# A change to a kernel

A Trainium2 kernel in Tile. Each change is traced through the code before it is run; then its result is given, and at the end why.

## The inputs

From the reference program:

~~~python
D_MODEL = 1024
BATCH = 1
SEQ = 1024
DEPTH = 1
DEC_BATCH = 8
DEC_SEQ = 1
PAST_LEN = 1024
PAGE_SIZE = 128
HEAD_DIM = 64
NSA_HEADS = 8
NSA_KV_HEADS = 2
NSA_REP = NSA_HEADS // NSA_KV_HEADS
CMP_LEN = 32
CMP_STRIDE = 16
SEL_LEN = 64
SEL_TOPK = 16
WINDOW = 512
Q_BLOCK = 128
ROPE_THETA = 10000.0
GDN_HEADS = 4
GDN_DK = 128
GDN_DV = 128
CONV_W = 4
GDN_CHUNK = 64
NSA_Q_W = NSA_HEADS * HEAD_DIM
NSA_KV_W = NSA_KV_HEADS * HEAD_DIM
GDN_QK_W = GDN_HEADS * GDN_DK
GDN_V_W = GDN_HEADS * GDN_DV
GDN_CONV_CH = 2 * GDN_QK_W + GDN_V_W
MIX_W = NSA_Q_W + GDN_V_W
IN_W = NSA_Q_W + 6 * NSA_KV_W + 3 * NSA_HEADS + GDN_CONV_CH + GDN_V_W + 2 * GDN_HEADS
_FF_RAW = -(-8 * D_MODEL // 3)
D_FF = -(-_FF_RAW // 256) * 256
NEG = -1e30
SEL_BONUS = 1e4
EPS = 1e-6
kernel_name = 'hybrid_nsa_gdn_decode_step'
F32 = jnp.float32
_drawn_inputs = setup_inputs
def setup_inputs(seed: int = 0) -> dict:
    key = jax.random.key(seed)
    ks = jax.random.split(key, 20)
    n_pages = PAST_LEN // PAGE_SIZE
    n_pool = DEC_BATCH * n_pages * 5 // 4
    w_buf = min(WINDOW, PAST_LEN)
    G, dh = NSA_KV_HEADS, HEAD_DIM
    nrm = jax.random.normal
    page_table = jax.random.permutation(ks[0], n_pool)[:DEC_BATCH * n_pages].reshape(DEC_BATCH, n_pages).astype(jnp.int32)
    return {
        'x_prompt': nrm(ks[1], (BATCH, SEQ, D_MODEL), F32),
        'x_sample': nrm(ks[2], (DEC_BATCH, DEC_SEQ, D_MODEL), F32),
        'cache_nsa_kv': nrm(ks[3], (DEPTH, n_pool, PAGE_SIZE, 4, G, dh), F32),
        'cache_nsa_win': nrm(ks[4], (DEPTH, DEC_BATCH, w_buf, 2, G, dh), F32),
        'state_gdn_S': 0.1 * nrm(ks[5], (DEPTH, DEC_BATCH, GDN_HEADS, GDN_DK, GDN_DV), F32),
        'state_gdn_conv': nrm(ks[6], (DEPTH, DEC_BATCH, CONV_W - 1, GDN_CONV_CH), F32),
        'page_table': page_table,
        'norm_mix': 1.0 + 0.02 * nrm(ks[7], (DEPTH, D_MODEL), F32),
        'w_in': nrm(ks[8], (DEPTH, D_MODEL, IN_W), F32) * D_MODEL ** -0.5,
        'nsa_cmp_pe': 0.1 * nrm(ks[9], (DEPTH, 2, CMP_LEN, dh), F32),
        'nsa_cmp_w': nrm(ks[10], (DEPTH, 2, CMP_LEN, dh, dh), F32) * (CMP_LEN * dh) ** -0.5,
        'gdn_conv_w': 0.5 * nrm(ks[11], (DEPTH, CONV_W, GDN_CONV_CH), F32),
        'gdn_a_log': jnp.log(jax.random.uniform(ks[12], (DEPTH, GDN_HEADS), F32, 1.0, 16.0)),
        'gdn_dt_bias': jnp.log(jnp.expm1(jax.random.uniform(ks[13], (DEPTH, GDN_HEADS), F32, 0.001, 0.1))),
        'gdn_norm': 1.0 + 0.02 * nrm(ks[14], (DEPTH, GDN_DV), F32),
        'w_out': nrm(ks[15], (DEPTH, MIX_W, D_MODEL), F32) * MIX_W ** -0.5,
        'norm_ffn': 1.0 + 0.02 * nrm(ks[16], (DEPTH, D_MODEL), F32),
        'w_gate_up': nrm(ks[17], (DEPTH, D_MODEL, 2 * D_FF), F32) * D_MODEL ** -0.5,
        'w_down': nrm(ks[18], (DEPTH, D_FF, D_MODEL), F32) * D_FF ** -0.5,
        'norm_final': 1.0 + 0.02 * nrm(ks[19], (D_MODEL,), F32),
    }
def setup_inputs(seed=0):
    import zlib
    import numpy as np
    out = dict(_drawn_inputs(seed))
    spreads = {}
    factors = {'gdn_norm': 6.652, 'norm_ffn': 4.133, 'norm_final': 2.824}
    for name, (base, spread) in spreads.items():
        noise = np.random.default_rng([zlib.crc32(name.encode()), seed]).standard_normal(out[name].shape)
        drawn = base * np.exp(spread * noise) if base else spread * noise
        out[name] = __import__('jax').numpy.asarray(drawn.astype(out[name].dtype))
    for name, factor in factors.items():
        out[name] = (out[name] * factor).astype(out[name].dtype)
    return out
~~~

## The kernel

This version passes the check below. Parts that the changes do not touch are left out, as marked.

~~~python
from contextlib import ExitStack
from itertools import chain
import numpy as np
import concourse.bass as bass
import concourse.tile as tile
from concourse import mybir
from concourse._compat import with_exitstack
F32 = mybir.dt.float32
F32R = mybir.dt.float32r
BF = mybir.dt.bfloat16
I32 = mybir.dt.int32
AF = mybir.ActivationFunctionType
OP = mybir.AluOpType
AX = mybir.AxisListType
D = 1024
T = 1024
NB = 8
NT = T + NB
CH = 344
FF = 2816
EPS = 1e-6
NEG = -1e30
PSUM = bass.MemoryType.PSUM
DRAM = bass.MemoryType.DRAM
ID, ONE, UIN, GSM, C2S, SEL, IDX, GE = 0, 128, 256, 384, 512, 528, 544, 560
BM, SB, MD, MW, MC, CW = 561, 565, 568, 696, 824, 1336
def _constants():
# ... lines 28 to 44 left out
    for b in range(8):
        end = np.arange(64)[None, :] * 16 + 31
        c[:, MC + 64 * b:MC + 64 * b + 64] = np.where(end > 128 * b + i[:, None], NEG, 0.0)
    inv = (10000.0 ** (-np.arange(32) * 2.0 / 64)).astype(np.float32)
    pos = np.minimum(np.arange(NT), T).astype(np.float32)
    ang = (pos[:, None] * inv[None, :]).astype(np.float64)
    co, si = np.cos(ang).astype(np.float32), np.sin(ang).astype(np.float32)
    rope = np.concatenate([co, co, si, -si], axis=1)
# ... lines 53 to 58 stand in the diff
    mm, tr = nc.tensor.matmul, nc.tensor.transpose
    V, S, G = nc.vector, nc.scalar, nc.gpsimd
    ld, send = nc.sync.dma_start, nc.sync.dma_start
    y_p, y_s, kv_p, win_p, S_p, conv_p, kv_s, win_s, S_s, conv_s = O
    xp = A['x_prompt'][0]
    xs = A['x_sample'].rearrange("b t d -> (b t) d")
    w_in = A['w_in'][0]
# ... lines 66 to 70 left out
    def pool(name, bufs=1, side="left", space=None):
        kw = {"space": space} if space is not None else {"side": side}
        return tc.tile_pool(name=name, bufs=bufs, reuse_waits="tile", **kw)
    dram = ctx.enter_context(tc.tile_pool(name="dram", bufs=1, space=DRAM))
    con = ctx.enter_context(pool("con"))
    q_scr = dram.tile([T, 512], F32, name="q_scr")
    w_scr = dram.tile([512, 256], F32, name="w_scr")
    c_scr = dram.tile([12, 128, T], F32, name="c_scr")
    z_scr = dram.tile([4, 128, T], F32, name="z_scr")
    u_scr = dram.tile([128, 32, 128], F32, name="u_scr")
    k_scr = dram.tile([8, 128, 2560], F32, name="k_scr")
    x_scr = dram.tile([2, 128, 32, 32], F32, name="x_scr")
    x2_scr = dram.tile([8, 128, 4, 128], F32, name="x2_scr")
# ... lines 84 to 90 stand in the diff
        tag = ALIAS.get(tag, tag) if tag not in ps_bufs else tag
        if tag == "g":
            return psg.tile([128, 512], F32, name="g", bufs=2)
        return ps_now[0].tile([128, 512], F32, name=tag, bufs=ps_bufs[tag])
    def psum_phase(p, **bufs):
        ps_now[0] = p
        ps_bufs.clear()
        ps_bufs.update(bufs)
    def schedule(*streams):
        clock = 0.0
        live = [[0.0, None, g] for g in streams]
        while live:
# ... lines 103 to 106 left out
            step = next(x[2], live)
# ... lines 108 to 114 left out
    def split(h, l, src):
        S.copy(h, src)
        V.tensor_tensor(l, src, h.bitcast(F32), op=OP.subtract)
    class Stores(list):
        def __init__(self, dma=None):
            self.dma = dma or send
        def flush(self):
            while self:
                self.dma(*self.pop(0))
        def put(self, dst, src):
            self.append((dst, src))
# ... lines 126 to 144 left out
    be = mp.tile([128, 9, 4], F32, name="be")
# ... lines 146 to 158 left out
        for _ in range(3):
# ... lines 160 to 166 left out
        S.activation(e, e, AF.Exp, scale=-1.0)
        s1, z2, r1 = (pool.tile(shape, F32, name=n) for n in ("sp1", "sp2", "spr"))
        V.tensor_scalar(s1, e, 2.0, None, op0=OP.add)
        V.reciprocal(s1, s1)
        V.tensor_tensor(s1, s1, e, op=OP.mult)
        V.tensor_tensor(z2, s1, s1, op=OP.mult)
# ... lines 173 to 175 left out
        V.scalar_tensor_tensor(r1, r1, 1.0, s1, op0=OP.add, op1=OP.mult)
        V.tensor_scalar(e, x, 0.0, None, op0=OP.max)
        V.scalar_tensor_tensor(r1, r1, 2.0, e, op0=OP.mult, op1=OP.add)
# ... lines 179 to 194 left out
        last = pc.tile([128, 12, 11], F32, name="last", bufs=1)
# ... lines 196 to 230 left out
        wh = pc.tile([128, 8, 128], F32R, name="ch_h")
        wl = pc.tile([128, 8, 128], F32R, name="ch_l")
        raw = pc.tile([128, 8, 128], F32, name="ch_raw")
        ld(raw, w_in[:, col:col + 128].rearrange("(k p) c -> p k c", p=128))
        S.copy(wh, raw)
        G.tensor_tensor(wl, raw, wh.bitcast(F32), op=OP.subtract)
# ... lines 237 to 245 left out
        p1 = left.enter_context(pool("p1", 1, "right"))
# ... lines 247 to 281 left out
        anchor, raws = [None], []
# ... lines 283 to 285 left out
                raw = raws[-1].tile([128, 352], F32, name="wraw", bufs=8 if len(raws) == 1 else 5)
# ... lines 287 to 290 left out
                h = pw.tile([128, 352], F32R, name="wh", bufs=10)
                l = pw.tile([128, 352], F32R, name="wl", bufs=10)
# ... lines 293 to 378 left out
        first = ExitStack()
# ... lines 380 to 439 left out
        V.tensor_scalar(be, be, 1.0, None, op0=OP.add)
# ... lines 441 to 451 left out
        V.tensor_tensor(kgs, pt, gc, op=OP.subtract)
# ... lines 453 to 455 left out
    HB = [128, 4, 128]
    def sumsq(gw, pv, tag):
        sq = gw.tile(HB, F32, name="sq", bufs=1)
        S.activation(sq, pv, AF.Square)
        ss = gw.tile([128, 4], F32, name=tag + "ss")
        V.tensor_reduce(out=ss, in_=sq, op=OP.add, axis=AX.X)
        V.tensor_scalar(ss, ss, EPS, None, op0=OP.add)
# ... lines 463 to 480 left out
        G.affine_select(out=dc, in_=dc, compare_op=OP.is_ge, fill=0.0, base=0,
                        pattern=[[0, 4], [1, 128]], channel_multiplier=-1)
# ... lines 483 to 499 left out
        X = gw.tile([128, 32, 32], F32, name="X", bufs=1)
# ... lines 501 to 534 left out
            def both(lhs, rhs, then):
                for n in range(2):
                    p = four(lambda o, h: mm(o, lhsT=lhs[n][:, h], rhs=rhs[n][:, h], start=True, stop=True))
                    then(n, p)
# ... lines 539 to 543 left out
            Y, XTn, Xn, Z = tiles("Y"), tiles("XTn"), tiles("Xn"), tiles("Z")
# ... lines 545 to 614 left out
        t0 = slice(128 * c, 128 * c + 128)
# ... lines 616 to 621 left out
        ke, kg, kT, aq, qg = (pk[:, n] for n in range(5))
# ... lines 623 to 648 left out
        V.tensor_tensor(aq, p, aq, op=OP.mult)
        G.tensor_tensor(qg, q_, qg, op=OP.mult)
# ... lines 651 to 657 left out
        t0 = slice(128 * c, 128 * c + 128)
        p = four(outp, "tp")
        sq = gw.tile(HB, F32, name="sq", bufs=1)
        S.activation(sq, p, AF.Square)
        os_ = gw.tile([128, 4], F32, name="oss")
        V.tensor_reduce(out=os_, in_=sq, op=OP.add, axis=AX.X)
# ... lines 664 to 678 left out
        for src in range(2):
# ... lines 680 to 689 left out
        for src in range(2):
# ... lines 691 to 703 left out
        for src in range(2):
# ... lines 705 to 745 left out
    def mixers(tail):
        with pool("mid") as mid, pool("psb", space=PSUM) as ps:
            psum_phase(ps, S=3, X=2, O=1)
            rest = front()
            ckt_, cvn_, gsc_ = (mid.tile(sh, F32, name=n) for sh, n in
                                (([128, 9, 64], "ckt"), ([64, 9, 128], "cvn"), ([128, 8, 24], "gsc")))
            V.memset(ckt_[:, :, 63], 0.0)
            sv.update(ckt=ckt_, cvn=cvn_, gsc=gsc_)
            cw, cst = compress_setup(mid)
            def attention_main():
                yield lambda: "gdn" in start and "nat2" in start
                with pool("at", 2) as at:
                    with pool("ac", 1) as tmp:
                        yield from compress_prompt(tmp, cw, cst)
                    with pool("as", 1) as tmp:
                        for g in range(2):
                            start["stack", g] = yield from attention_stacks(at, tmp, g)
                    yield lambda: "nat" in start
                    start.update(free=1)
                    with pool("aq", 2) as aq, pool("aw", 2) as aw:
                        start.update(aq=aq, aw=aw)
                        yield lambda: done["P"] == 17
            start, done = {}, dict(Q=0, A=0, F=0, C=0, P=0, W=0)
# ... lines 769 to 775 stand in the diff
            neg = lg.tile([128, 8, 24], F32, name="neg")
            V.tensor_scalar(neg, gab[:, :8, :24], -1.0, None, op0=OP.mult)
            V.tensor_copy(sv['gsc'].rearrange("p i (g b h) -> p i g h b", g=2, b=3),
                          softplus(lg, neg, [128, 8, 24]).rearrange("p i (g h b) -> p i g h b", g=2, b=3))
        yield from gdn_prepare(start)
        yield from gdn_scan(start)
        start.update(gdn=1)
        yield lambda: "free" in start and done["C"] >= 1
        yield from sample_gdn()
        yield from sample_attention(cw, cst)
        hT = start["hT"] = residual_tiles(tail.enter_context(pool("ht", 1, "right")))
        rn = start["rn"] = tail.enter_context(pool("rn", 1, "right")).tile([128, 9], F32, name="rn")
        with pool("rs", 1, "right") as op:
# ... lines 789 to 799 stand in the diff
            yield lambda: "aq" in start and done["A"] >= u - 1 and done["C"] >= u - 3
            q = load_queries(start["aq"], g, i)
# ... lines 802 to 871 left out
        t0 = slice(128 * i, 128 * i + 128)
        qn = aw.tile([128, 4, 64], F32, name="qn")
# ... lines 874 to 877 left out
        qt = aw.tile([128, 512], F32R, name="qt_a", bufs=3)
        qo = aw.tile([128, 512], F32R, name="qo", bufs=3)
# ... lines 880 to 889 left out
        w0 = 128 * max(0, i - 4)
        return 128 * (i + 1), w0, 128 * (i + 1) - w0
    def score_maxima(aw, st, q, g, i):
        nk, w0, nw_ = window(i)
        md, mw, mc = maskb[:, 0:128], maskb[:, 128:256], maskb[:, 256 + 64 * i:320 + 64 * i]
        qt, qo = q
# ... lines 896 to 952 left out
        V.tensor_tensor(sm, sm, pw.bitcast(F32), op=OP.mult)
        s1, t1, z2, r1 = (aw.tile(sh, F32, name=n) for n in ("s1", "t1", "z2", "r1"))
        V.tensor_scalar(s1, sm, 1.0, None, op0=OP.add)
# ... lines 956 to 958 left out
        V.tensor_tensor(z2, t1, t1, op=OP.mult)
# ... lines 960 to 966 left out
        V.scalar_tensor_tensor(r1, r1, 1.0, t1, op0=OP.add, op1=OP.mult)
# ... lines 968 to 981 left out
        nk, w0, nw_ = window(i)
        md, mw, mc = maskb[:, 0:128], maskb[:, 128:256], maskb[:, 256 + 64 * i:320 + 64 * i]
        qt, qo = q
# ... lines 985 to 988 left out
        O = bank("O")
# ... lines 990 to 993 left out
        late = []
# ... lines 995 to 1016 left out
        t0 = slice(128 * i, 128 * i + 128)
# ... lines 1018 to 1036 left out
        sq = gw.tile([128, 64], F32, name="sg_sq", bufs=1)
        csf = cs[:, 0:8].rearrange("p m b -> p (m b)")
        V.tensor_tensor(sq, csf, csf, op=OP.mult)
# ... lines 1040 to 1050 left out
        V.tensor_tensor(qk, q_, k_, op=OP.mult)
# ... lines 1052 to 1078 left out
        V.tensor_tensor(vn, vn, bt, op=OP.mult)
        V.tensor_tensor(o, pv[:, :, 0], eg, op=OP.mult)
        V.tensor_tensor(qk, qk, vn, op=OP.mult)
        V.tensor_tensor(o, o, qk, op=OP.add)
# ... lines 1083 to 1097 left out
        sq = gw.tile([128, 32], F32, name="sg_sq2", bufs=1)
        of = o.rearrange("p h b -> p (h b)")
        V.tensor_tensor(sq, of, of, op=OP.mult)
# ... lines 1101 to 1105 left out
        V.tensor_tensor(of, of, ro, op=OP.mult)
        S.activation(zs, zs, AF.Silu)
        V.scalar_tensor_tensor(o, o, nw, zs, op0=OP.mult, op1=OP.mult)
# ... lines 1109 to 1116 left out
        G.iota(io, pattern=[[0, 1]], base=0, channel_multiplier=1)
# ... lines 1118 to 1141 left out
        V.tensor_scalar(gt, gt, 1.0, None, op0=OP.add)
# ... lines 1143 to 1162 left out
                ks = sw.tile([128, 1024], F32, name="ks", bufs=4)
# ... lines 1164 to 1191 left out
                kw = sw.tile([128, 512], F32, name="kw", bufs=4)
# ... lines 1193 to 1310 left out
    CUTS = ((0, 384), (384, 384), (768, 264))
# ... lines 1312 to 1315 left out
        at.tiles, at.pool = H, hp
        return at
    def residual(op, hT):
        for t in range(9):
# ... lines 1320 to 1324 left out
            for k4 in range(2):
                p = bank("g")
                pv = p.rearrange("p (k t) -> p k t", k=4)
                for k in range(4):
                    kk = 4 * k4 + k
# ... lines 1330 to 1349 stand in the diff
            out.append((k, h, l))
        return out
# ... lines 1352 to 1358 stand in the diff
        keep = Stores()
        for m in range(8):
            wh, wl = w.pop(0)
            p = bank("g")
            for i, (k, mh, ml) in enumerate(mix):
                for j, (x, y) in enumerate(((wh, mh), (wh, ml), (wl, mh))):
                    mm(p[:, :n], lhsT=x[:, k], rhs=y[:, :n], start=i == 0 and j == 0, stop=i == 7 and j == 2)
                if i % 2 and i < 7:
                    yield 0.96, OGAP
            V.tensor_tensor(hT(m, t0), hT(m, t0), p[:, :n], op=OP.add)
# ... lines 1369 to 1377 stand in the diff
        a0, n0 = CUTS[c]
# ... lines 1379 to 1388 stand in the diff
        v = op.tile([128, 3], F32, name="vo", bufs=1)
        V.memset(v, 1.0)
# ... lines 1391 to 1411 stand in the diff
        def parts(n, src):
            t = B[n]
            for k in (slice(0, 2), slice(2, 4)):
                S.copy(t[0][:, k], src[:, k])
                (G if k.start else V).tensor_tensor(t[1][:, k], src[:, k], t[0][:, k].bitcast(F32), op=OP.subtract)
                yield
        def sub(out, x, y):
# ... lines 1419 to 1434 stand in the diff
    W_GU = A['w_gate_up'][0]
    count = {"raw": 0, "si": 0}
    def ring(gw, kind, first, shape, dtype=F32):
        n = count[kind]
        count[kind] += 1
        return gw.tile(shape, dtype, name=f"q{first + n % 3}")
    def gu_raw(gw, k2, cols, slot=None):
        raw = gw.tile([128, 4, 256], F32, name=f"q{slot}") if slot else ring(gw, "raw", 7, [128, 4, 256])
        n = 256 // len(cols)
        for x, o in enumerate(cols):
            i = ld(raw[:, :, n * x:n * x + n], W_GU[512 * k2:512 * k2 + 512, o:o + n].rearrange("(k p) c -> p k c", p=128))
        return raw, i
    def wsplit(dst, src, eng=None):
# ... lines 1448 to 1479 stand in the diff
        for k2 in range(2):
            raw, i = gu_raw(gw, k2, (o,))
            r.append(raw)
        if u % 2 and u // 2 < NB:
            with tc.issue_after(i.ins):
                ld(win_s[u // 2, 0:511], win_c[u // 2, 1:512])
        return r
    WS, WL = (V, V), (V, G)
    def both(x, y):
        for _ in zip(x, y):
            yield
        yield from y
    def run(plan, n):
        for x in range(n):
# ... lines 1494 to 1524 stand in the diff
            tag, b = ORDER[n]
            new = (tag, q) not in banks
            if new:
                banks[tag, q] = bank(tag)
            p = banks[tag, q][:, :258]
            bh, bl = B[b]
            for k in range(nk):
                c = slice(128 * k, 128 * k + 128)
                for j, (x, y) in enumerate(((0, bh), (0, bl), (1, bh))):
                    mm(p, lhsT=w[n][:, x, c], rhs=y[:, k, 258 * q:258 * q + 258], start=new and k == 0 and j == 0,
                       stop=k == nk - 1 and j == 2, skip_group_check=True)
            yield q, n, p
            next(prep, None)
    SERIAL = [(q, n) for q in range(2) for n in range(7)]
    PAIRED = [(q, n) for n in range(7) for q in range(2)]
# ... lines 1540 to 1587 left out
    def combo(pools, b, x, shape, dtype=F32R):
        name = SLOT[b]
        return pools[name[0] == "T"].tile(shape, dtype, name=name + "hl"[x])
    def group_raw(gw, g):
        r = [gw.tile([128, NT], F32, name=f"q{x}") for x in range(4)]
        for x in range(4):
            ld(r[x], g_scr[1 + 4 * g + x])
        return r
    POOLED = ()
    def group_build(pools, r, g, C, spare=None):
        n1, n2 = slice(0, HN), slice(HN, NT)
        plan = {}
        def loc(x, t):
            return [r[x + k][:, t] for k in range(2)]
        b11, b12, b21, b22 = loc(0, n1), loc(0, n2), loc(2, n1), loc(2, n2)
        def part(step, b, src):
            def hi():
                c = combo(pools, b, g % 2, [128, 2, 2, HN])
                C[b] = c[:, 0], c[:, 1]
                for k in range(2):
                    S.copy(c[:, 0, k], src[k])
            def lo():
                for k in range(2):
                    (G if k and b in POOLED and g else V).tensor_tensor(
                        C[b][1][:, k], src[k], C[b][0][:, k].bitcast(F32), op=OP.subtract)
            plan.setdefault(step, []).append(hi)
            plan.setdefault(step + (1 if spare is not None else 3), []).append(lo)
        def sub(step, o, a, b, eng=G):
            def f():
                for k in range(2):
                    eng.tensor_tensor(o[k], a[k], b[k], op=OP.subtract)
            plan.setdefault(step, []).append(f)
        if spare is not None:
# ... lines 1621 to 1625 left out
            sub(8, b11, b22, t1, V)
            part(9, "T2", b11)
            part(10, (1, 0), b21)
            sub(11, b21, b21, b11)
            part(11, "T1", t1)
# ... lines 1631 to 1648 stand in the diff
        g, m = v // 4, v % 4
        ld(raw, A['w_down'][0, 128 + 512 * g:640 + 512 * g, 256 * m:256 * m + 256].rearrange("(k p) c -> p k c", p=128))
# ... lines 1651 to 1666 stand in the diff
        ld(gf, _ap(A['norm_final'], 0, [[0, 128], [1, D]]))
        for x, j in enumerate((0, 21)):
            for dst, b, src in ((gs, ((0, 0), "T3")[x], g_scr[j]),
                                (wd, ("T2", (1, 0))[x], A['w_down'][0, 128 * j:128 * j + 128])):
                n = src.shape[-1]
                raw = gw.tile([128, n], F32, name=f"q{2 * x + (dst is wd)}")
                ld(raw, src)
                t = combo(pools, b, 1, [128, 2, n])
                S.copy(t[:, 0], raw)
                G.tensor_tensor(t[:, 1], raw, t[:, 0].bitcast(F32), op=OP.subtract)
                dst.append((t[:, 0], t[:, 1]))
                yield
        yield gs, wd, gf
    def last_down(fw, pools, acc, gs, wd, gf):
        for t in (8, 0, 1, 2, 3, 4, 5, 6, 7):
            c0 = 128 * t if t < 8 else NT - 128
            y = combo(pools, ("T4", (1, 1))[t % 2], 1, [128, D], F32)
            p = ps_now[0].tile([128, 1024], F32, name="Y", bufs=3)
# ... lines 1685 to 1695 left out
            V.tensor_scalar(ss, ss, 1.0 / D, EPS, op0=OP.mult, op1=OP.add)
            rs = rsqrt(fw, ss, [128, 1], "y")
            V.scalar_tensor_tensor(y, p, rs, gf, op0=OP.mult, op1=OP.mult)
            if t < 8:
                ld(y_p[0, c0:c0 + 128], y)
# ... lines 1701 to 1743 stand in the diff
            keep = Stores()
            raws = pair_raw(gw, 1)
            C = [{} for _ in range(5)]
            for u in range(20):
                if u < 19:
                    w_next, a = unit_weights(gw, hT.pool, u + 1, raws)
                    prep = pair_weights(w_next, *a)
                    if u < 18:
                        raws = pair_raw(gw, u + 2)
                else:
# ... lines 1754 to 1757 left out
                    prep = both(pair_weights(w_next, *a[0]), group_build(pools, gr, 0, C[0], spare))
                if u % 2 == 0:
                    sis = gate_pair(gw, B, w, prep)
                else:
                    up_pair(tw, B, w, prep, sis, 1 + u // 2 * 2, keep)
                for _ in prep:
# ... lines 1764 to 1802 stand in the diff
            last_down(gw, pools, acc, *[x for x in last if x][0])
_INS = ['x_prompt', 'x_sample', 'cache_nsa_kv', 'cache_nsa_win', 'state_gdn_S', 'state_gdn_conv', 'page_table',
        'norm_mix', 'w_in', 'nsa_cmp_pe', 'nsa_cmp_w', 'gdn_conv_w', 'gdn_a_log', 'gdn_dt_bias', 'gdn_norm',
        'w_out', 'norm_ffn', 'w_gate_up', 'w_down', 'norm_final']
_OUTS = [(1, 1024, 1024), (8, 1, 1024), (1, 1, 1024, 4, 2, 64), (1, 1, 512, 2, 2, 64), (1, 1, 4, 128, 128),
         (1, 1, 3, 1536), (1, 8, 1, 4, 2, 64), (1, 8, 512, 2, 2, 64), (1, 8, 4, 128, 128), (1, 8, 3, 1536)]
def kernel(**inputs):
# ... lines 1810 to 1812 left out
    arrays, args = {}, {}
# ... lines 1814 to 1816 left out
    for name, a in data.items():
        arrays[f"in_{name}_dram"] = a
        args[name] = nc.dram_tensor(f"in_{name}_dram", a.shape, mybir.dt.from_np(a.dtype), kind="ExternalInput").ap()
# ... lines 1820 to 1824 left out
~~~

## The check

Each version is built for the chip and then run in the instruction-level simulator with its race detector on. The run must end, and the outputs must be finite and agree with the reference within bounds. A version can fail by a data race, a semaphore race, a deadlock, NaN or inf, wrong values, a read of memory that it has not written, or a refusal by the build. The simulator fills memory that was never written with NaN and refuses most reads of bytes that still belong to an earlier tile. Tile gives a tile its slot at its first write; tiles of one tag take their slots in the order in which the code first writes them, while other ready work may be reordered; a deadlock over slots is found when the kernel is built.

## Change 1, to the kernel above

~~~diff
--- before.py
+++ after.py
@@ -53,6 +53,16 @@
     return c, rope
 def _ap(a, off, pat):
     return bass.AP(tensor=a.tensor, offset=a.offset + off, ap=[list(p) for p in pat])
+class InOrder:
+    def __init__(self, tc, engine):
+        self.tc, self.engine = tc, engine
+    def __getattr__(self, name):
+        op = getattr(self.engine, name)
+        def issue(*args, **kw):
+            i = op(*args, **kw)
+            self.tc.keep_in_program_order(i)
+            return i
+        return issue
 @with_exitstack
 def hybrid_step(ctx, tc, A, O, phases=9, mix=None):
     nc = tc.nc
@@ -84,7 +94,8 @@
     h_scr = dram.tile([8, 128, NT], F32, name="h_scr")
     g_scr = dram.tile([22, 128, NT], F32, name="g_scr")
     m_scr = dram.tile([D, NT], F32, name="m_scr") if mix is None else mix
-    psg = ctx.enter_context(tc.tile_pool(name="psg", bufs=2, space=PSUM))
+    psg_stack = ctx.enter_context(ExitStack())
+    psg = psg_stack.enter_context(tc.tile_pool(name="psg", bufs=2, space=PSUM))
     ps_now, ps_bufs = [None], {}
     ALIAS = {"mm": "X", "tp": "S", "gd": "g"}
     def bank(tag="mm"):
@@ -753,6 +764,12 @@
             sv.update(ckt=ckt_, cvn=cvn_, gsc=gsc_)
             cw, cst = compress_setup(mid)
             def attention_main():
+                nonlocal S, V, G, mm, tr
+                S = InOrder(tc, S)
+                V = InOrder(tc, V)
+                G = InOrder(tc, G)
+                t_ = InOrder(tc, nc.tensor)
+                mm, tr = t_.matmul, t_.transpose
                 yield lambda: "gdn" in start and "nat2" in start
                 with pool("at", 2) as at:
                     with pool("ac", 1) as tmp:
@@ -769,7 +786,7 @@
             schedule(rest(start), attention_main(), small_streams(cw, cst, start, done, tail), attention_post(start, done),
                      attention_queries(start, done), attention_offsets(start, done), attention_maxima(start, done),
                      attention_values(start, done))
-        return start["hT"], start["rn"], start["oq"], start["op"]
+        return start["hT"], start["rn"], start["oq"], start["op"], start["last"]
     def small_streams(cw, cst, start, done, tail):
         yield lambda: "k" in start
         with pool("lg", 1, "left") as lg:
@@ -789,11 +806,13 @@
             yield from residual(op, hT)
         op = start["op"] = tail.enter_context(ExitStack())
         op = start["oq"] = start["op"].enter_context(pool("oq", 1, "right"))
-        for c in range(3):
+        for c in range(2):
             last = max(u for u, (i, g) in enumerate(UNITS) if i < 3 * c + 3)
             yield from out_proj(op, hT, c, lambda: done["W"] > last)
-            if c < 2:
-                norm_stats(op, hT, rn, c)
+            for _ in norm_stats(op, hT, rn, c):
+                pass
+        start["last"] = ([out_weights(op, m) for m in range(2)], out_mix(op, 2, (4, 5, 6, 7)),
+                         [out_raw(op, m) for m in (2, 3)])
     UNITS = [(i, g) for i in (2,1,0,5,4,3,7,6) for g in range(2)]
     def attention_queries(start, done):
         for u, (i, g) in enumerate(UNITS):
@@ -1330,20 +1349,30 @@
                     tr(pv[:, k, :n].bitcast(F32R), x[:n, 128 * kk:128 * kk + 128], identr[:n, :n])
                 S.copy(hT.tiles[k4][:, :, c0:c0 + n], pv[:, :, :n])
                 yield 0.25, 0.5
-    def out_weights(op, c, m):
-        raw = op.tile([128, 8, 128], F32, name="woraw", bufs=2)
+    def out_raw(op, m, gw=None, slot=None):
+        raw = gw.tile([128, 8, 128], F32, name=f"q{slot}") if slot else op.tile([128, 8, 128], F32, name="woraw", bufs=2)
         ld(raw, A['w_out'][0, :, 128 * m:128 * m + 128].rearrange("(k p) c -> p k c", p=128))
-        wh = op.tile([128, 8, 128], F32R, name="woh", bufs=2)
-        wl = op.tile([128, 8, 128], F32R, name="wol", bufs=2)
+        return raw
+    def out_weights(op, m, raw=None, gw=None, slots=None, eng=None):
+        raw = out_raw(op, m) if raw is None else raw
+        if slots:
+            wh, wl = (gw.tile([128, 8, 128], F32R, name=f"q{x}") for x in slots)
+        else:
+            wh = op.tile([128, 8, 128], F32R, name="woh", bufs=2)
+            wl = op.tile([128, 8, 128], F32R, name="wol", bufs=2)
         S.copy(wh, raw)
-        (G if c < 2 else V).tensor_tensor(wl, raw, wh.bitcast(F32), op=OP.subtract)
+        (eng or G).tensor_tensor(wl, raw, wh.bitcast(F32), op=OP.subtract)
         return wh, wl
+    def mix_raw(op, c, k, name="mraw"):
+        a, n = CUTS[c]
+        raw = op.tile([128, 384], F32, name=name, bufs=2)
+        ld(raw[:, :n], m_scr[128 * k:128 * k + 128, a:a + n])
+        return raw
     def out_mix(op, c, ks):
-        a, n = CUTS[c]
+        n = CUTS[c][1]
         out = []
         for k in ks:
-            raw = op.tile([128, 384], F32, name="mraw", bufs=2)
-            ld(raw[:, :n], m_scr[128 * k:128 * k + 128, a:a + n])
+            raw = mix_raw(op, c, k)
             h = op.tile([128, 384], F32R, name="mh", bufs=8)
             l = op.tile([128, 384], F32R, name="ml", bufs=8)
             split(h[:, :n], l[:, :n], raw[:, :n])
@@ -1352,7 +1381,7 @@
     def out_proj(op, hT, c, ready):
         a, n = CUTS[c]
         t0 = slice(a, a + n)
-        w = [out_weights(op, c, m) for m in range(2)]
+        w = [out_weights(op, m) for m in range(2)]
         mix = out_mix(op, c, (4, 5, 6, 7))
         yield ready
         mix += out_mix(op, c, (0, 1, 2, 3))
@@ -1369,9 +1398,14 @@
             keep.flush()
             keep.put(h_scr[m][:, t0], hT(m, t0))
             if m < 6:
-                w.append(out_weights(op, c, m + 2))
+                w.append(out_weights(op, m + 2))
             yield 0.96, OGAP
         keep.flush()
+    def out_part(p, w, mix, ks, n):
+        for i in ks:
+            k, mh, ml = mix[i]
+            for j, (x, y) in enumerate(((0, mh), (0, ml), (1, mh))):
+                mm(p, lhsT=w[x][:, k], rhs=y[:, :n], start=i == 0 and j == 0, stop=i == 7 and j == 2)
     def pieces(c):
         return [(x, a, min(128, CUTS[c][1] - a)) for x, a in enumerate(range(0, CUTS[c][1], 128))]
     def norm_stats(op, hT, r, c):
@@ -1379,10 +1413,16 @@
         t0 = slice(a0, a0 + n0)
         acc = op.tile([128, 384], F32, name="sqo", bufs=2)
         S.activation(acc[:, :n0], hT(0, t0), AF.Square)
-        for m in range(1, 8):
-            sq = op.tile([128, 384], F32, name="mraw", bufs=2)
-            S.activation(sq[:, :n0], hT(m, t0), AF.Square)
-            (V if m % 2 or c == 2 else G).tensor_tensor(acc[:, :n0], acc[:, :n0], sq[:, :n0], op=OP.add)
+        yield
+        sq = []
+        for m in range(1, 9):
+            if m < 8:
+                sq.append(op.tile([128, 384], F32, name="mraw", bufs=2))
+                S.activation(sq[-1][:, :n0], hT(m, t0), AF.Square)
+            if m > 1:
+                (V if m % 2 == 0 or c == 2 else G).tensor_tensor(acc[:, :n0], acc[:, :n0], sq[m - 2][:, :n0], op=OP.add)
+            if m < 8:
+                yield
         p = bank("g")
         for x, a, n in pieces(c):
             mm(p[:n, x:x + 1], lhsT=acc[:, a:a + n], rhs=ones[:, 0:1], start=True, stop=True)
@@ -1391,21 +1431,29 @@
         for x, a, n in pieces(c):
             V.tensor_scalar(v[:n, x:x + 1], p[:n, x:x + 1], 1.0 / D, EPS, op0=OP.mult, op1=OP.add)
         V.tensor_copy(r[:, 3 * c:3 * c + 3], rsqrt(op, v, [128, 3], "f"))
+        yield
     HN = NT // 2
     def norm_ffn(op, hT, r, B, gff, c):
         a0, n0 = CUTS[c]
-        p = ps_now[0].tile([128, 1024], F32, name="Y", bufs=2)
+        p = bank("Y")
         for x, a, n in pieces(c):
             mm(p[:, a:a + n], lhsT=bc(r[:n, 3 * c + x:3 * c + x + 1], 128), rhs=ident[:n, :n], start=True, stop=True)
-        for m in range(8):
-            h = hT(m, slice(a0, a0 + n0))
-            V.scalar_tensor_tensor(h, h, gff[:, m:m + 1], p[:, :n0], op0=OP.mult, op1=OP.mult)
-            for nh in range(2):
-                a, b = max(a0, HN * nh), min(a0 + n0, HN * nh + HN)
-                if a < b:
-                    hi, lo = (t[:, m % 4, a - HN * nh:b - HN * nh] for t in B[m // 4, nh])
-                    S.copy(hi, hT(m, slice(a, b)))
-                    (G if m % 2 else V).tensor_tensor(lo, hT(m, slice(a, b)), hi.bitcast(F32), op=OP.subtract)
+        yield
+        low = []
+        for m in range(9):
+            late, low = low, []
+            if m < 8:
+                h = hT(m, slice(a0, a0 + n0))
+                V.scalar_tensor_tensor(h, h, gff[:, m:m + 1], p[:, :n0], op0=OP.mult, op1=OP.mult)
+                for nh in range(2):
+                    a, b = max(a0, HN * nh), min(a0 + n0, HN * nh + HN)
+                    if a < b:
+                        hi, lo = (t[:, m % 4, a - HN * nh:b - HN * nh] for t in B[m // 4, nh])
+                        S.copy(hi, hT(m, slice(a, b)))
+                        low.append((lo, hT(m, slice(a, b)), hi.bitcast(F32)))
+            for x in late:
+                (V if m % 2 and c == 2 else G).tensor_tensor(*x, op=OP.subtract)
+            yield
     def token_sums(hT, B, hp, tw):
         ha, hb = hT.tiles
         n1, n2 = slice(0, HN), slice(HN, NT)
@@ -1419,16 +1467,17 @@
             V.tensor_tensor(out, x, y, op=OP.subtract)
         for n in ("T3", "T2", "T1"):
             B[n] = [tw.tile([128, 4, HN], F32R, name=n + x) for x in "hl"]
-        sub(ha[:, :, n1], ha[:, :, n2], ha[:, :, n1])
-        yield
-        sub(ha[:, :, n2], hb[:, :, n2], ha[:, :, n2])
-        yield
+        def both(out, x, y):
+            for k in (slice(0, 2), slice(2, 4)):
+                sub(out[:, k], x[:, k], y[:, k])
+                yield
+        yield from both(ha[:, :, n1], ha[:, :, n2], ha[:, :, n1])
+        yield from both(ha[:, :, n2], hb[:, :, n2], ha[:, :, n2])
         yield from parts("T3", ha[:, :, n2])
-        sub(hb[:, :, n2], hb[:, :, n2], ha[:, :, n1])
-        yield
+        yield from both(hb[:, :, n2], hb[:, :, n2], ha[:, :, n1])
         yield from parts("T2", hb[:, :, n2])
         yield from parts("T1", ha[:, :, n1])
-        sub(hb[:, :, n1], hb[:, :, n1], hb[:, :, n2])
+        yield from both(hb[:, :, n1], hb[:, :, n1], hb[:, :, n2])
         yield "end"
         B["T4"] = [hp.tile([128, 4, HN], F32R, name=f"b01{x}") for x in "hl"]
         yield from parts("T4", hb[:, :, n1])
@@ -1448,32 +1497,33 @@
         h, l = (dst[:, x].rearrange("p (k c) -> p k c", c=128) for x in range(2))
         S.copy(h, src)
         (eng or V).tensor_tensor(l, src, h.bitcast(F32), op=OP.subtract)
-    def pair_tiles(gw, ht, u):
+    def pair_tiles(gw, ht, u, slots=range(7)):
         if u % 2 == 0:
-            return [gw.tile([128, 2, 512], F32R, name=f"q{x}") for x in range(7)]
+            return [gw.tile([128, 2, 512], F32R, name=f"q{x}") for x in slots]
         a = ht.tile([128, 4, 2, 512], F32R, name="hTa")
         b = ht.tile([128, 3, 2, 512], F32R, name="hTb")
         return [a[:, x] for x in range(4)] + [b[:, x] for x in range(3)]
-    def plain_weights(gw, j, dst):
-        for k2 in range(2):
-            raw, _ = gu_raw(gw, k2, (128 * j, FF + 128 * j), 7 + k2)
+    def plain_weights(gw, j, dst, slots, eng=None):
+        raws = [gu_raw(gw, k2, (128 * j, FF + 128 * j), slots[k2])[0] for k2 in range(2)]
+        for k2, raw in enumerate(raws):
             for x in range(2):
-                wsplit(dst[2 * x + k2], raw[:, :, 128 * x:128 * x + 128])
-        return dst
+                yield
+                wsplit(dst[2 * x + k2], raw[:, :, 128 * x:128 * x + 128], eng)
     PIECES = ((0, 258), (258, 258), (516, 252), (768, 264))
-    def plain_piece(gw, B, w, si, q):
+    def plain_piece(gw, B, w, si, q, between):
         a, n = PIECES[q]
         nh = a // HN
         t0 = slice(a - HN * nh, a - HN * nh + n)
-        ps = []
         for x in range(2):
             p = bank()
             dense(p[:, :n], lambda k: w[2 * x + k // 4][:, 0, 128 * (k % 4):128 * (k % 4) + 128],
                   lambda k: w[2 * x + k // 4][:, 1, 128 * (k % 4):128 * (k % 4) + 128],
                   lambda k: B[k // 4, nh][0][:, k % 4, t0], lambda k: B[k // 4, nh][1][:, k % 4, t0], 8)
-            ps.append(p)
-        S.activation(si[:, a:a + n], ps[0][:, :n], AF.Silu)
-        V.tensor_tensor(si[:, a:a + n], si[:, a:a + n], ps[1][:, :n], op=OP.mult)
+            if x == 0:
+                S.activation(si[:, a:a + n], p[:, :n], AF.Silu)
+            else:
+                V.tensor_tensor(si[:, a:a + n], si[:, a:a + n], p[:, :n], op=OP.mult)
+            between()
     def pair_raw(gw, u):
         o = FF * (u % 2) + 128 * (1 + 2 * (u // 2))
         r = []
@@ -1494,31 +1544,35 @@
             for f in plan.get(x, ()):
                 f()
             yield
-    def parts(plan, step, dst, src, eng, lag=1):
-        plan.setdefault(step, []).append(lambda: S.copy(dst[0], src))
+    def parts(plan, step, dst, src, eng, lag=2):
+        plan.setdefault(step, []).append(lambda: S.copy(dst()[0], src))
         plan.setdefault(step + lag, []).append(
-            lambda: eng.tensor_tensor(dst[1], src, dst[0].bitcast(F32), op=OP.subtract))
+            lambda: eng.tensor_tensor(dst()[1], src, dst()[0].bitcast(F32), op=OP.subtract))
     def pair_weights(w, a11, a12, a21, a22):
         plan = {}
         def part(step, n, src, eng):
-            parts(plan, step, [w[n][:, x].rearrange("p (k c) -> p k c", c=128) for x in range(2)], src, eng)
+            def dst():
+                return [w[n][:, x].rearrange("p (k c) -> p k c", c=128) for x in range(2)]
+            parts(plan, step, dst, src, eng)
         def add(step, eng, out, x, y, op):
             plan.setdefault(step, []).append(lambda: eng.tensor_tensor(out, x, y, op=op))
         part(0, 0, a11, V)
-        add(1, WS[0], a11, a11, a21, OP.subtract)
-        part(2, 1, a11, V)
-        add(3, WS[1], a11, a22, a11, OP.subtract)
+        add(3, V, a11, a11, a21, OP.subtract)
         part(3, 3, a12, V)
-        part(4, 2, a11, V)
+        part(4, 1, a11, V)
         add(5, G, a21, a21, a22, OP.add)
-        add(6, G, a12, a12, a11, OP.subtract)
-        part(7, 4, a21, V)
-        part(8, 5, a22, WL[0])
-        part(9, 6, a12, WL[1])
-        return run(plan, 14)
+        part(6, 5, a22, V)
+        add(7, V, a11, a22, a11, OP.subtract)
+        part(8, 2, a11, V)
+        add(9, G, a12, a12, a11, OP.subtract)
+        part(9, 4, a21, V)
+        part(12, 6, a12, G)
+        return run(plan, 15)
+    def pair_blocks(raws):
+        return [r[:, :, 128 * x:128 * x + 128] for x in range(2) for r in raws]
     def unit_weights(gw, ht, u, raws):
-        return pair_tiles(gw, ht, u), [r[:, :, 128 * x:128 * x + 128] for x in range(2) for r in raws]
-    ORDER = ("X", (0, 0)), ("V", "T3"), ("X", "T2"), ("g", (1, 0)), ("X", "T1"), ("V", "T4"), ("X", (1, 1))
+        return pair_tiles(gw, ht, u), pair_blocks(raws)
+    ORDER = ("X", (0, 0)), ("V", "T3"), ("X", "T2"), ("Y", (1, 0)), ("X", "T1"), ("V", "T4"), ("X", (1, 1))
     def pair_products(B, w, nk, prep, order):
         banks = {}
         for q, n in order:
@@ -1631,18 +1685,17 @@
             part(12, "T4", b21)
             part(13, (1, 1), b22)
             return run(plan, 15)
-        e = 4
         part(0, (0, 0), b11)
-        sub(e, b11, b12, b11)
-        part(e, (1, 0), b21)
-        sub(2 * e, b12, b22, b12)
-        part(3 * e, "T3", b12)
-        part(3 * e, "T1", b11)
-        sub(4 * e, b12, b22, b11)
-        part(5 * e, "T2", b12)
-        part(6 * e, (1, 1), b22)
-        sub(6 * e, b21, b21, b12)
-        part(7 * e + 2, "T4", b21)
+        part(1, (1, 0), b21)
+        part(2, (1, 1), b22)
+        sub(4, b11, b12, b11)
+        sub(8, b12, b22, b12)
+        sub(12, b22, b22, b11)
+        sub(16, b21, b21, b22)
+        part(14, "T1", b11)
+        part(18, "T3", b12)
+        part(22, "T2", b22)
+        part(28, "T4", b21)
         return run(plan, 36)
     def down_raw(gw, v):
         raw = gw.tile([128, 4, 256], F32, name=f"q{9 - v % 2}")
@@ -1651,16 +1704,31 @@
         return [raw[:, 2 * k:2 * k + 2, 128 * x:128 * x + 128] for x in range(2) for k in range(2)]
     def down_tiles(gw, tw, v):
         t = [(tw if x == 13 else gw).tile([128, 2, 2, 256], F32R, name=f"q{x}")
-             for x in ((10, 11, 12, 13) if v % 2 else (4, 5, 6, 7))]
+             for x in ((13, 11, 12, 10) if v % 2 else (4, 5, 6, 7))]
         return [t[n // 2][:, n % 2] for n in range(7)]
     def down_pair(C, w, acc, m, prep, first):
-        for q, n, p in pair_products(C, w, 2, prep, PAIRED):
+        banks = {}
+        for n, (tag, b) in enumerate(ORDER):
+            new = tag not in banks
+            if new:
+                banks[tag] = ps_now[0].tile([128, 2, 512], F32, name="Z", bufs=4)
+            p = banks[tag][:, :, :258]
+            bh, bl = C[b]
+            for q in range(2):
+                for k in range(2):
+                    c = slice(128 * k, 128 * k + 128)
+                    for j, (x, y) in enumerate(((0, bh), (0, bl), (1, bh))):
+                        mm(p[:, q], lhsT=w[n][:, x, c], rhs=y[:, k, 258 * q:258 * q + 258],
+                           start=new and k == 0 and j == 0, stop=k == 1 and j == 2, skip_group_check=True)
+                if not q:
+                    next(prep, None)
             m1, h = ((0, 0), (1, 1), (1, 0), (0, 0), (1, 1), (1, 0), (0, 1))[n]
-            a = acc(m + m1, slice(HN * h + 258 * q, HN * h + 258 * q + 258))
+            a = acc(m + m1, slice(HN * h, HN * h + HN)).rearrange("p (q n) -> p q n", q=2)
             if first and n in (0, 1, 2, 6):
                 S.copy(a, p)
             else:
                 V.tensor_tensor(a, a, p, op=OP.add)
+            next(prep, None)
     def last_weights(gw, pools):
         gs, wd = [], []
         gf = combo(pools, "T1", 1, [128, D], F32)
@@ -1701,43 +1769,118 @@
             else:
                 ld(y_s[:, 0], y[120:128])
     tail = ExitStack()
-    hT, rn, oq, op_stack = mixers(tail)
+    hT, rn, oq, op_stack, last_out = mixers(tail)
     mix_stack.close()
+    RES = {(0, 1): 0, (1, 1): 1, (2, 1): 3, (3, 0): 2}
+    RES_OF = (0, 1, 3, 2)
     with tail, pool("hn") as hp, pool("gw") as gw:
         gff = gw.tile([128, 8], F32, name="gff")
         ld(gff, _ap(A['norm_ffn'], 0, [[1, 128], [128, 8]]))
         B = {(k, n): [hp.tile([128, 4, HN], F32R, name=f"b{k}{n}{x}") for x in "hl"] for k in range(2) for n in range(2)}
         with pool("psc", space=PSUM) as ps:
-            psum_phase(ps, mm=2)
-            for c in range(2):
-                norm_ffn(oq, hT, rn, B, gff, c)
-            w0 = plain_weights(gw, 0, [gw.tile([128, 2, 512], F32R, name=f"q{x}") for x in range(4)])
+            psum_phase(ps, mm=4, Y=2)
+            S, V, G = InOrder(tc, S), InOrder(tc, V), InOrder(tc, G)
+            op = oq
+            wo, mix, wraw = last_out
+            wraw.append(out_raw(op, 4, gw, 12))
+            w0 = [gw.tile([128, 2, 512], F32R, name=f"q{x}") for x in range(4)]
+            p0 = plain_weights(gw, 0, w0, (8, 7))
+            next(p0)
+            n2 = CUTS[2][1]
+            cut = slice(CUTS[2][0], NT)
+            norm = [norm_ffn(op, hT, rn, B, gff, c) for c in range(3)]
+            raws = [mix_raw(op, 2, k, ("mraw", "sqo")[k // 2]) for k in range(4)]
+            next(norm[0])
+            banks = []
+            NE = 5
+            for m in range(NE):
+                if m > 1:
+                    wo.append(out_weights(op, m, wraw[m - 2], gw, ((4, 5), (6, 9), (10, 11))[m - 2], (V, G)[m % 2]))
+                banks.append(bank("g" if m % 3 == 2 else "mm")[:, :n2])
+                out_part(banks[m], wo[m], mix, range(4), n2)
+            def mixes(ks):
+                for k in ks:
+                    h = op.tile([128, 384], F32R, name="mh", bufs=8)
+                    l = op.tile([128, 384], F32R, name="ml", bufs=8)
+                    split(h[:, :n2], l[:, :n2], raws[k][:, :n2])
+                    mix.append((k, h, l))
+            for x in range(3):
+                next(norm[0])
+            mixes((0, 1))
+            next(norm[0])
+            mixes((2, 3))
+            for _ in norm[0]:
+                pass
+            next(norm[1])
+            stats = norm_stats(op, hT, rn, 2)
+            keep = Stores()
+            for m in range(8):
+                if m >= NE:
+                    banks.append(bank("g" if m % 3 == 2 else "mm")[:, :n2])
+                out_part(banks[m], wo[m], mix, range(4, 8) if m < NE else range(8), n2)
+                V.tensor_tensor(hT(m, cut), hT(m, cut), banks[m], op=OP.add)
+                keep.flush()
+                keep.put(h_scr[m][:, cut], hT(m, cut))
+                next(stats)
+                if m < 2:
+                    wo.append(out_weights(op, m + 5, eng=(V, G)[m]))
+                elif m == 2:
+                    wo.append(out_weights(op, 7, None, gw, (4, 5), G))
+                next(norm[1], None)
+                if m > 2:
+                    next(p0, None)
+            keep.flush()
+            for x in norm[0], norm[1], p0:
+                for _ in x:
+                    pass
             s0, s1 = (ring(gw, "si", 10, [128, NT]) for _ in range(2))
-            plain_piece(gw, B, w0, s0, 0)
-            w1 = plain_weights(gw, 21, [gw.tile([128, 2, 512], F32R, name=f"q{x}") for x in (4, 5, 6, 9)])
-            plain_piece(gw, B, w0, s0, 1)
-            norm_stats(oq, hT, rn, 2)
-            norm_ffn(oq, hT, rn, B, gff, 2)
-            op_stack.close()
-            tw = tail.enter_context(pool("tw", 1, "right"))
-            sums = token_sums(hT, B, hp, tw)
-            plain_piece(gw, B, w1, s1, 0)
-            plain_piece(gw, B, w1, s1, 1)
-            next(sums)
-            next(sums)
-            for x in (2, 3):
-                for w, si in ((w0, s0), (w1, s1)):
-                    plain_piece(gw, B, w, si, x)
-                    for _ in range(3):
-                        if next(sums, "end") == "end":
-                            break
+            w1 = [gw.tile([128, 2, 512], F32R, name=f"q{x}") for x in (4, 5, 6, 9)]
+            p1 = plain_weights(gw, 21, w1, (7, 8))
+            todo, pools = [], [hp]
+            def last_norm():
+                next(stats)
+                yield
+                yield from p1
+                next(norm[2])
+                yield
+                yield from norm[2]
+                op_stack.close()
+                pools.append(tail.enter_context(pool("tw", 1, "right")))
+                todo.append(token_sums(hT, B, hp, pools[1]))
+            early = last_norm()
+            def before():
+                for _ in range(3):
+                    next(early, None)
+            def after():
+                for _ in range(2):
+                    if todo and next(todo[0], "end") == "end":
+                        todo.clear()
+            plain_piece(gw, B, w0, s0, 0, lambda: next(early))
+            plain_piece(gw, B, w0, s0, 1, before)
+            plain_piece(gw, B, w0, s0, 2, before)
+            for _ in early:
+                pass
+            sums, tw = todo[0], pools[1]
+            for x in range(3):
+                plain_piece(gw, B, w1, s1, x, after)
+            raws = pair_raw(gw, 0)
+            plain_piece(gw, B, w0, s0, 3, after)
+            w, a = pair_tiles(gw, None, 0, range(4)), pair_blocks(raws)
+            first = pair_weights(w, *a)
+            def ahead():
+                for _ in range(3):
+                    next(first)
+                after()
+            plain_piece(gw, B, w1, s1, 3, ahead)
             ld(g_scr[0], s0)
             ld(g_scr[21], s1)
+        psg_stack.close()
         with pool("psd", space=PSUM) as ps:
-            psum_phase(ps, X=4, V=2)
-            pools = (hp, tw)
-            w, a = unit_weights(gw, hT.pool, 0, pair_raw(gw, 0))
-            for _ in pair_weights(w, *a):
+            psum_phase(ps, X=4, V=2, Y=2)
+            for t in 'Y':
+                bank(t)
+            w += pair_tiles(gw, None, 0, range(4, 7))
+            for _ in first:
                 next(sums, None)
             for _ in sums:
                 pass
@@ -1764,39 +1907,41 @@
                     pass
                 w = w_next
             keep.flush()
+        with pool("psf", space=PSUM) as ps:
+            psum_phase(ps)
             acc = residual_tiles(hT.pool)
-            ld(acc.tiles[0][:, 2:4], h_scr[2:4].rearrange("m p n -> p m n"))
-            ld(acc.tiles[1], h_scr[4:8].rearrange("m p n -> p m n"))
-            res = combo(pools, (1, 1), 1, [128, 2, NT], F32)
-            ld(res, h_scr[0:2].rearrange("m p n -> p m n"))
             a = a[1]
             last = []
             for v in range(20):
                 g, i = v // 4, v % 4
-                if i == 0:
-                    if g < 4:
-                        build = group_build(pools, group_raw(gw, g + 1), g + 1, C[g + 1])
-                    else:
-                        build = last_weights(gw, pools)
                 wp = iter(())
                 if v < 19:
                     w_next = down_tiles(gw, tw, v + 1)
                     wp = pair_weights(w_next, *a)
                     if v < 18:
                         a = down_raw(gw, v + 2)
+                if i == 0:
+                    if g < 4:
+                        res = combo(pools, "T4", (g + 1) % 2, [128, 2, NT], F32)
+                        ld(res, h_scr[2 * RES_OF[g]:2 * RES_OF[g] + 2].rearrange("m p n -> p m n"))
+                        build = group_build(pools, group_raw(gw, g + 1), g + 1, C[g + 1])
+                    else:
+                        build = last_weights(gw, pools)
                 def steps():
                     for n in range(14):
                         next(wp, None)
                         if i or n > 11:
                             last.append(next(build, None))
                         yield
-                down_pair(C[g], w, acc, 2 * i, steps(), v == 0)
+                down_pair(C[g], w, acc, 2 * i, steps(), g == 0)
                 for _ in wp:
                     pass
                 if i == 3:
                     last += list(build)
-                if v == 0:
-                    G.tensor_tensor(acc.tiles[0][:, 0:2], acc.tiles[0][:, 0:2], res, op=OP.add)
+                if (g, i) in RES:
+                    for m in range(2):
+                        a_, r_ = acc(2 * RES[g, i] + m, slice(0, NT)), res[:, m]
+                        G.tensor_tensor(a_, a_, r_, op=OP.add)
                 w = w_next
         with pool("pse", space=PSUM) as ps:
             psum_phase(ps)
~~~

### Trace

1. Hunks in order.
- a. New class `InOrder`: each issued instruction is passed to `tc.keep_in_program_order`.
- b. `psg` (tag "g", 2 banks) moves into `psg_stack`, closed before "psd".
- c. `attention_main` wraps S, V, G, mm, tr.
- d. `mixers` returns `start["last"]`; `small_streams` projects c=0,1 only and prefetches woh/wol, mh/ml (k=4..7) and two "woraw" for c=2.
- e. `out_raw`, `out_weights`: optional gw slots q4..q6 and q9..q12; `mix_raw` and `out_part` are new.
- f. `norm_stats`, `norm_ffn`, `token_sums`, `plain_weights` become finer generators; `norm_ffn` uses `bank("Y")`, one bank.
- g. `pair_weights` has a new plan of 15 steps with lag 2; ORDER "g" becomes "Y".
- h. `group_build` is reordered; `down_tiles` slots are permuted; `down_pair` uses "Z" [128,2,512], bufs=4.
- i. Tail: psc mm=4,Y=2; psd X=4,V=2,Y=2; psf Z; the residual is added through RES.

2. PSUM banks. psc: g 2 + mm 4 + Y 2 = 8. psd after `psg_stack.close()`: 4+2+2 = 8. psf: 4 tiles × 2 banks = 8. `norm_ffn` writes `p[:, a:a+n]` up to column 384 of 512. `for t in 'Y': bank(t)` makes a tile that is never written, so it takes no slot. The Trainium skill does not say whether the builder accepts that.

3. Bank use in the c=2 projection. m=0,1,3,4 take "mm" (4 slots) and m=2 takes "g". Do m=6,7 block? They need the mm tiles of m=0,1, which are released by the `V.tensor_tensor` adds traced earlier. m=5 takes the second "g". The stats bank "g" comes after the add of m=2. For Y, norm[0] and norm[1] take the two slots, and norm[2] starts only after norm[0] has been drained. Each group starts at i=0,j=0 and stops at i=7,j=2 in a bank of its own.

4. Tags "mraw" and "sqo" (bufs=2). `raws` k=0,1 use mraw and k=2,3 use sqo; the c=1 acc and sq readers are all traced earlier. `mixes` reads them before the first `next(stats)` writes a new sqo. In `norm_stats`, trip m=3 writes sq[2] into sq[0]'s slot, whose add was traced at m=2. sq holds hT(1..7), and `sq[m-2]` for m=2..8 covers all seven. There are 8 calls of `next(stats)`: the first squares hT(0), and call m squares hT(m) just after the add of m. The ninth call, in `last_norm`, finishes the generator. mh has 8 slots for 4+4 tiles.

5. w_out weights. `wraw` = [2,3 in woraw; 4 in q12], and index m−2 matches. At second-loop m=0, `out_weights(op,5)` loads woraw (raw 2 already split) and writes woh in wo[0]'s slot after `out_part` of m=0. m=1 does the same for wo[6]. At m=2, wo[7] takes q4/q5 after wo[2]'s last matmul. wo[m] is therefore at index m. A woraw for 7 waits on raw 5's split, which is traced earlier.

6. gw single-slot tags. `p0` loads q8 and q7 on its first `next`, and its four splits run at m=3..6. s0 is q10, first written in `plain_piece` after wo[4] (q10/q11) is consumed at m=4. s1 is q11. w1 (q4,5,6,9) is split after m=7. Its raws q7,q8 follow p0's splits. `pair_raw(gw,0)` takes ring q7,q8 after p1 is drained.

7. `early`, counted by hand. Call 1 runs the stats and call 2 loads the p1 raws. Piece 1 makes six calls: three splits, then the fourth split plus the norm[2] matmul, then norm m=0,1. Piece 2 reads B[.,1] columns 0..252, which are tokens 516..768, written by norm[1] (384..768, drained). norm[2] writes columns 252..516, which piece 3 reads only after `for _ in early`. `token_sums` starts after norm[2], so its in-place subs see normalised hT, and the h_scr stores were flushed earlier.

8. T4 reuses tags b01h/b01l in hp, while B[0,1] is still read by pieces 2 and 3. Could T4 be traced too early? The yields before "end" number 2+2+2+2+2+2+2 = 14, so "end" is the 15th. `after` runs 6 times for w1 pieces 0..2 (12 calls), then twice for the w0 piece 3. The first gives calls 13 and 14; the second returns "end" and clears `todo`. `B["T4"]` is created only in psd, after the last plain piece. T4's first write also needs B[0,1] released: ORDER reads (0,0), (1,0) and (1,1), never (0,1).

9. `first`. Tiles q0..q3 are created after w0's last piece. `ahead` runs steps 0..5, which touch w[0], w[3] and w[1] only. Step 6 needs w[5] and runs after `w +=` extends the same list in place; `dst()` is lazy. q4..q6 follow w1's last piece.

10. The `pair_weights` plan with lag 2:
- w0 hi at 0, lo at 2, before a11 −= a21 at 3.
- w3 from a12 at 3/5, with a12 changed at 9.
- w1 at 4/6, with a11 changed at 7.
- a21 += a22 at 5, after its read at 3.
- w5 = a22; w2 at 8/10; w4 at 9/11; w6 at 12/14, and 14 < 15.

The values equal the old plan's. Step 14 is drained by `for _ in wp`, or by the equivalent loop over `prep`.

11. `group_build` without spare (lo lag 3). (0,0) lo is at 3 and b11 changes at 4. (1,0) lo at 4 comes before the change at 16, and (1,1) lo at 5 before the change at 12. T1 = b12−b11, T3 = b22−b12 (step 8, old b22), T2 = b22−T1, T4 = b21−T2. T4 lo is at 31 < 36. These match the old values.

12. The residual tile `res` uses the T4 slot of parity (g+1)%2. That slot last held C[g−1]["T4"], read by group g−1's matmuls, which are traced earlier. For g=0 it is B["T4"]'s "l" tile, if SLOT maps it there; SLOT is among the left-out lines. `res` is read at i=1 (g=0,1,2) or at i=0 (g=3). The build advances 2 steps in i=0 and 14 per later i, so step 28 falls in i=2, after the read. The pairs are: g0 rows 0,1 to acc 0,1; g1 rows 2,3 to acc 2,3; g2 RES_OF 3 and RES 3, rows 6,7; g3 rows 4,5 to acc 4,5. Every add follows the g=0 `S.copy` of those rows, at v=0,1,2,3. G works on SBUF operands only.

13. `down_pair`. With `first`, the copies at n=0,1,2,6 cover (0,0), (1,1), (1,0) and (0,1), each before its adds. Every matmul stays within one bank, and `start` is set per q-bank. Three Z tiles are used per call against 4 slots. Reads spanning two banks keep partitions in dim 0. On the hardware the mid-group read is allowed when synchronised, as the Trainium skill page "PSUM — Partial Sum Buffer" states. There are 14 `next(prep)` calls, matching `steps()`. acc is first written by the copies, in tags hTa/hTb, after the last gate/up unit.

14. `down_tiles` for odd v puts w0,w1 in q13 and w6 in q10. The raws q8,q9 hold v+1 and v+2. At v, `down_raw(v+2)` takes q(9−v%2), whose earlier raw v was consumed during v−1. The first tiles for v=0 and the use of `spare` lie in left-out lines. The build's `combo` writes in i=0 go to the other parity, used by g−1.

15. Program order. InOrder pins engines to trace order, so a slot wait on a later-traced reader would deadlock. Steps 3 to 14 found none. mm and tr stay wrapped from `attention_main` onward. The SBUF total cannot be formed from the printed lines.

16. Weighing. No fault was found in the printed lines. The riskiest access is the T4 write over b01, closed by `todo.clear()` on "end". Next comes `res` in the T4 slot, closed by step 28 following its read. The remaining risk lies in slot order under InOrder in the left-out mixer code and in the unwritten Y tile. The forecast is a pass.

Verdict before the run: it passes the check (chance of passing: 66 in 100).

### Result

The version deadlocked.

~~~text
DeadlockException: Deadlock detected!
Tile qo_6051 (needed by I-6052, InstMemset from kernel.py::62) is waiting for a slot of tag 'qo' (without tag= or offset=, a tile's tag is its name) of pool 'aq' (bufs=3); all of that tag's slots are held by qo_5826, qo_5841, qo_5926.
Tile qn_7078 (needed by I-7079, InstDMACopy from kernel.py::893) is waiting for a slot of tag 'qn' (without tag= or offset=, a tile's tag is its name) of pool 'aq' (bufs=2); all of that tag's slots are held by qn_6299, qn_6673.
Tile qt_a_6050 (needed by I-6099, InstTensorCopy from kernel.py::62) is waiting for a slot of tag 'qt_a' (without tag= or offset=, a tile's tag is its name) of pool 'aq' (bufs=3); all of that tag's slots are held by qt_a_5825, qt_a_5840, qt_a_5925.
Tile S_6159 (needed by I-6160, InstMatmult from kernel.py::62) is waiting for a slot of tag 'S' (without tag= or offset=, a tile's tag is its name) of pool 'psb' (bufs=3); all of that tag's slots are held by S_6094, S_6101, S_6128.
If the tiles on a line above must be live at the same time, raise bufs= for their tag or give some of them another tag.
  line 1966, in kernel: with tile.TileContext(nc) as tc:
~~~

## Trying a fix

The memset of `qo_6051` and the copy into `qt_a_6050` want a fourth slot; the three of each tag are held. `attention_queries` waits only for `done["A"] >= u - 1 and done["C"] >= u - 3`, so unit 3 may be traced at C=0, with units 0, 1 and 2 still owing their values pass, which reads `qt, qo = q`. The wrappers in `attention_main` pin S, V, G and the matmuls to that order, so the work that would free a slot is queued behind the blocked write. `S_6159`, and likely `qn_7078`, are stuck behind it. One repair is to let freeing work overtake the write, as before. Tightening the one gate would leave the other interleaved streams pinned too; the pinning of the final projection and FFN has its own line under "psc".

~~~diff
--- before.py
+++ after.py
@@ -765,10 +765,4 @@
             cw, cst = compress_setup(mid)
             def attention_main():
-                nonlocal S, V, G, mm, tr
-                S = InOrder(tc, S)
-                V = InOrder(tc, V)
-                G = InOrder(tc, G)
-                t_ = InOrder(tc, nc.tensor)
-                mm, tr = t_.matmul, t_.transpose
                 yield lambda: "gdn" in start and "nat2" in start
                 with pool("at", 2) as at:
~~~

The mixer streams regain the freedom with which the kernel above passed, so the write of `qo_6051` no longer blocks its engine. S, V and G are still pinned from "psc" on, once; matmuls there become free, but tags keep their first-write order and the printed trace order frees each slot in time. No space or bank count changes. The risk is a fault in the rewritten tail, or in its left-out lines, that this deadlock hid. Chance of passing: 84 in 100.

The patched version passed the check.

The run confirms that deleting the wrap block clears the deadlock; the patched version was not run on a chip. The patch cures the fault and gives up pinning in the mixer streams and of matmuls in the tail. "waits only for" is too narrow: the gate also asks `"aq" in start`. That units 0 to 2 still owe their values pass rests on left-out increments. That `S_6159` is stuck behind the blocked write is inferred, since the message names no reader that a held slot waits for. The patch removes all the wraps at once, so the run does not show which pinned engine closed the cycle. No other printed place needs mending.

## Why change 1 failed

The deciding rule comes from the message and the code: a first write needs a free slot, and a pinned engine cannot pass an instruction that waits for one. The gate and `bufs=3` also stand in the passing kernel. There Tile could hold the write back and run the later readers first, and that freedom was the protection that the wraps took away.

On a chip. The build stops while the instructions are being ordered, so no program exists and nothing reaches a chip.

The trace in hindsight. Step 15 named the right danger, "a slot wait on a later-traced reader would deadlock", though such a wait deadlocks only where the reader is itself held behind the blocked write. It then closed the matter with "Steps 3 to 14 found none". The slot checks in those steps covered the output projection and the tail, never the attention streams. Hunk c was listed in step 1 and never traced, although `nonlocal` pins all eight scheduled streams, whose code had relied on free reordering.

Step 16 put this risk in "the left-out mixer code". The gate `done["C"] >= u - 3` and `name="qo", bufs=3` were both printed. Setting one against the other suggests a fourth tile traced while three are live, enough to rank deadlock first even without the left-out increments.

The counts in steps 4, 7, 8 and 12 hold on recount. The unwritten Y tile from step 2 and the tail's wrap of S, V and G also stand in the patched version, which passed.

To carry over. When a change pins engines to trace order over existing interleaved streams, especially through a `nonlocal` rebind, compare each prefetch gate's look-ahead with the tag's `bufs`. A first write traced before the last reader of the slot it needs can deadlock once the engines are pinned.
